# A change to a kernel

A Trainium2 kernel in raw Bass. Each change is traced through the code before it is run; then its result is given, and at the end why.

## The inputs

From the reference program:

~~~python
D_MODEL = 1024
BATCH = 1
SEQ = 512
DEPTH = 1
RWKV_HEADS = 8
RWKV_HEAD_DIM = 64
RWKV_DIM = RWKV_HEADS * RWKV_HEAD_DIM
RWKV_W_LORA = 64
RWKV_A_LORA = 64
RWKV_G_LORA = 128
RWKV_GN_EPS = 64e-5
MLA_HEADS = 8
MLA_Q_LORA = 256
MLA_KV_LORA = 128
MLA_NOPE_DIM = 64
MLA_ROPE_DIM = 32
MLA_V_DIM = 64
MLA_DIM = MLA_HEADS * MLA_V_DIM
ROPE_BASE = 10000.0
DIFF_HEADS = 4
DIFF_QK_DIM = 64
DIFF_V_DIM = 2 * DIFF_QK_DIM
DIFF_DIM = DIFF_HEADS * DIFF_V_DIM
REL_BUCKETS = 32
REL_MAX_DISTANCE = 128
D_FF = 2816
CONV_WIDTH = 3
N_BRANCHES = 3
Q_BLOCK = 128
NORM_EPS = 1e-6
RWKV_COLS = 3 * RWKV_DIM + RWKV_W_LORA + RWKV_A_LORA + RWKV_G_LORA
MLA_COLS = MLA_Q_LORA + MLA_KV_LORA + MLA_ROPE_DIM
DIFF_COLS = 2 * (DIFF_HEADS * 2 * DIFF_QK_DIM) + DIFF_DIM
GATE_COLS = N_BRANCHES * D_MODEL
IN_COLS = RWKV_COLS + MLA_COLS + DIFF_COLS + GATE_COLS
IN_SPLITS = (RWKV_COLS, RWKV_COLS + MLA_COLS, RWKV_COLS + MLA_COLS + DIFF_COLS)
DEPTH_2 = 2
HEAD_DIM = 64
NSA_HEADS = 8
def setup_inputs(seed=0):
    out = dict(first_inputs(seed))
    for name, value in second_inputs(seed + 1).items():
        if name != "x":
            out[name + "_2"] = value
    return out
def setup_inputs(seed=0):
    import zlib
    import numpy as np
    out = dict(_drawn_inputs(seed))
    spreads = {}
    factors = {'b_gate': 2.701,
     'rwkv_w2': 42.75,
     'rwkv_a0': 5.14,
     'rwkv_k_k': 21.028,
     'rwkv_k_a': 3.632,
     'rwkv_ln_w': 15.892,
     'rwkv_ln_b': 42.897,
     'mla_q_norm': 8.0,
     'mla_kv_norm': 8.0,
     'diff_subln': 12.096,
     'ffn_conv_b': 12.802,
     'cmp_pe_2': 8.0,
     'gm_ln_g_2': 4.086,
     'gm_ln_b_2': 4.77,
     'gm_bs_2': 3.224,
     'norm_ffn': 5.568}
    for name, (base, spread) in spreads.items():
        noise = np.random.default_rng([zlib.crc32(name.encode()), seed]).standard_normal(out[name].shape)
        drawn = base * np.exp(spread * noise) if base else spread * noise
        out[name] = jnp.asarray(drawn.astype(out[name].dtype))
    for name, factor in factors.items():
        out[name] = (out[name] * factor).astype(out[name].dtype)
    return out
~~~

## The kernel

This version passes the check below. Parts that the changes do not touch are left out, as marked.

~~~python
import itertools
import math
from contextlib import ExitStack
import numpy as np
import concourse.bass as bass
from concourse import mybir
F32 = mybir.dt.float32
F32R = mybir.dt.float32r
BF16 = mybir.dt.bfloat16
I32 = mybir.dt.int32
ALU = mybir.AluOpType
ACT = mybir.ActivationFunctionType
AX = mybir.AxisListType.X
MUL, ADD, SUB, MAX = ALU.mult, ALU.add, ALU.subtract, ALU.max
# ... lines 15 to 18 left out
NST = 5
NWS = 3
HID = 11
# ... lines 22 to 24 left out
GC = math.sqrt(2.0 / math.pi)
def c128(start):
    return np.arange(start, start + 128)
# ... lines 28 to 70 left out
    at, off = 0, {}
# ... lines 72 to 86 left out
    def __init__(self, nc, ctx, known):
        self.nc, self.ctx = nc, ctx
        self.known = known
        self.at = {}
        self.sems = {}
        self.value = {}
# ... lines 93 to 104 left out
class Side:
    def __init__(self, points, eng, engine_sem):
        self.points, self.eng, self.engine_sem = points, eng, engine_sem
        points.sem(engine_sem)
        self.passed = {}
# ... lines 110 to 114 left out
        self.points.at[point] = (self.engine_sem, self.points.value[self.engine_sem])
    def wait_ge(self, *point):
        if self.points.known is not None:
            self.reached(*self.points.known[point])
    def own(self):
        self.reached(self.engine_sem, self.points.value[self.engine_sem])
    def reached(self, name, value):
        if value and self.passed.get(name, 0) < value:
            self.passed[name] = value
            self.eng.wait_ge(self.points.sem(name), value)
def fe(cols, name, idx, kt, rows=None):
    return [(name, idx, c128(k * 128) if rows is None else rows[k * 128:(k + 1) * 128], cols) for k in range(kt)]
def finish(steps):
    for _ in steps:
        pass
# ... lines 130 to 134 left out
    for _, n in zip(main, itertools.cycle(pace)):
        for _ in range(n):
            next(side, None)
        yield
    for _ in side:
        yield
def alternate(*gens):
    gens = list(gens)
    while gens:
        for g in list(gens):
            if next(g, gens) is gens:
                gens.remove(g)
            else:
                yield
# ... lines 149 to 165 left out
class Memory:
    def __init__(self, nc, ctx, tag):
        self.nc = nc
        self.at = 16512
# ... lines 170 to 172 left out
        self.kc, self.vec = self.sb("kc", kn), self.sb("vec", vn)
# ... lines 174 to 181 left out
        self.HH, self.HL = self.tiles("HH", 8, F32R), self.tiles("HL", 8, F32R)
        self.nrm_at = self.at
        self.nrm = self.tiles("nrm", 6)
        self.st = [self.sb(f"st{i}", 1024) for i in range(NST)]
        self.wh = [self.sb(f"wh{i}", 1024, F32R) for i in range(NWS)]
        self.wl = [self.sb(f"wl{i}", 1024, F32R) for i in range(NWS)]
        self.base, self.end = self.at, 229312
        top = self.base + (self.end - self.base) // 64 * 64
        self.top = top
        t4 = T * 4
        self.AH, self.AL = self.tiles("AH", 12, F32R, top - 24 * t4), self.tiles("AL", 12, F32R, top - 12 * t4)
# ... lines 193 to 197 left out
        self.rkv, self.rs, self.S, self.U = [], [], [], []
# ... lines 199 to 229 left out
        lo, hi = self.room(self.base), self.room(self.base + 8 * t4)
# ... lines 231 to 236 left out
        r = self.room(self.base + 8 * t4)
        self.cs2 = r("cs2", 1024)
        self.qT, self.ks, self.kw, self.kvc = [r(f"qT{i}", 512) for i in range(4)], r("ks", 512), r("kw", 512), r("gw", 1024)
# ... lines 240 to 242 left out
        self.kcr, self.vcr, self.nst = r("kcr", 32), [r(f"vcr{i}", 64) for i in range(2)], [nst[:, 4 * i:4 * i + 4] for i in range(6)]
        assert r.at[0] <= top - 23 * t4, (r.at[0], top - 23 * t4, self.base, top)
# ... lines 245 to 257 stand in the diff
        self.MGL = self.tiles("mgl", 2, F32R, self.base + 20 * t4) + self.tiles("mgl", 5, F32R, top - 23 * t4) + self.tiles("mgl", 1, F32R, top - 12 * t4)
        self.cw1 = [self.sb(f"cw1{j}", 2048, at=top - n * t4) for j, n in enumerate((23, 12))]
        self.tmp = [t[:, part(h)] for t in self.nrm[3:6] for h in range(2)]
        self.ps = [ctx.enter_context(nc.psum_tensor(f"ps{i}_{tag}", [128, T], F32))[:, :] for i in range(8)]
    def sb(self, name, cols, dt=F32, at=None):
        off = self.at if at is None else at
        size = cols * (2 if dt == BF16 else 4)
        if at is None:
            self.at += (size + 63) // 64 * 64
        return self.nc.alloc_sbuf_tensor_at(name, [128, cols], dt, offset=off).ap()
# ... lines 268 to 276 left out
        take.at = end
# ... lines 278 to 286 left out
        at, n = self.koff[name]
        return self.kc[:, at + a:at + (n if b is None else b)]
    def V(self, name, i):
        at, n = self.voff[name]
# ... lines 291 to 293 left out
        at, n = self.voff[name]
        return self.vec[:, at:at + n]
class Cursor:
    def __init__(self):
        self.at = 0
    def pad(self):
        self.at = (self.at + 7) // 8 * 8
def drawn(gen, side, n):
    for _ in gen:
        for _ in range(n):
            next(side, None)
    for _ in range(n):
# ... lines 306 to 314 left out
class Pe:
    def __init__(self, eng, points, m, specs, banks):
        self.e, self.m, self.w = eng, m, Side(points, eng, "pe_done")
        self.specs, self.banks = specs, banks
        self.cur = Cursor()
# ... lines 320 to 326 stand in the diff
        self.banks[key] = b
        return self.m.ps[b]
# ... lines 329 to 332 left out
    def weights(self, spec):
# ... lines 334 to 338 left out
        cols = slice(j * 128, j * 128 + 128)
# ... lines 340 to 346 left out
    def linear(self, key, specs, hi, lo, ready, ring):
        out = self.bank(key, ring)
        n = len(specs)
        for i, s in enumerate(specs):
            wh, wl, used = self.weights(s)
            if ready:
                self.w.wait_ge(*ready[i])
            self.mm(out, wh, hi[i], i == 0, False)
            self.mm(out, wh, lo[i], False, False)
            end = [key] if i == n - 1 else []
            self.mm(out, wl, hi[i], False, i == n - 1, *end, *used)
# ... lines 358 to 373 stand in the diff
                    self.mm(out[:, tt], wl, hi[i][:, tt], False, i == n - 1, *([key] if h and i == n - 1 else []), *(used if h else []))
                if h == 0 and i == 1:
# ... lines 376 to 381 stand in the diff
        def products(h, some):
            tt, out = part(h), outs[h]
            for i in some:
                if h == 0:
                    blocks.append(self.weights(specs[i]))
                    self.w.wait_ge(*ready[i])
                wh, wl, used = blocks[i]
                self.mm(out[:, tt], wh, hi[i][:, tt], i == 0, False)
                self.mm(out[:, tt], wh, lo[i][:, tt], False, False)
# ... lines 391 to 398 left out
    def wide(self, key, specs, hi, lo, ready, ring, n=512):
        out = [self.bank(key + (tb,), ring) for tb in range(4)]
        for i, (name, idx, rows, cols) in enumerate(specs):
            at = self.cur.at % 8
            for j in range(4):
                wh, wl, used = self.weights((name, idx, rows, cols[j * 128:(j + 1) * 128]))
            s, cc = (self.cur.at - 1) // 8 % NWS, slice(at * 128, at * 128 + n)
            wh, wl = self.m.wh[s][:, cc], self.m.wl[s][:, cc]
# ... lines 407 to 416 left out
    def sums(self, key, i, n, sq, ring=(7,)):
# ... lines 418 to 438 left out
        nrm, ones = self.m.nrm, self.m.C("ones")
# ... lines 440 to 450 left out
    def rwkv_small(self):
        m = self.m
        keys = [("rwkv wg", i) for i in range(2)]
        outs = [self.bank(key, (0, 1)) for key in keys]
        specs = [fe(c128(ct * 128), "w_in", (0,), 8) for ct in (12, 13)]
        for i in range(8):
            self.w.wait_ge("lo", "mix", i)
            for key, out, s in zip(keys, outs, specs):
                wh, wl, used = self.weights(s[i])
# ... lines 460 to 469 left out
    def early(self):
        m = self.m
        base = 1792
        cols = [c128(base + i * 128) for i in range(3)] + [np.tile(np.arange(base + 384, base + 416), 4)]
        keys = [("cq", i) for i in range(3)] + [("kr",)]
        for key, c in zip(keys + [("dqk", i) for i in range(4)], cols + [c128(base + 416 + i * 128) for i in range(4)]):
# ... lines 476 to 490 left out
    def rwkv_front(self, st, q, fill):
# ... lines 492 to 494 left out
        ring, yb = ((2, 3), (4,)) if st == 0 else ((5, 6), (7,))
# ... lines 496 to 506 left out
        w.wait_ge(q, "kk squared")
# ... lines 508 to 580 left out
        ring, yb = ((2, 3), (4,)) if st == 0 else ((5, 6), (7,))
# ... lines 582 to 605 left out
    def rwkv_end(self, st, q):
        m, w, s = self.m, self.w, self.m.rs[st]
        ring = (2, 3) if st == 0 else (5, 6)
# ... lines 609 to 614 left out
        w.wait_ge(q, "y squared")
# ... lines 616 to 640 left out
    def turned(self, b, P, nk, point, rows=128):
        for kt in range(nk):
            t = self.e.transpose(b[0:rows, kt * 128:(kt + 1) * 128], P[:, kt * 128:kt * 128 + rows], self.m.C("ident"))
            if kt == nk - 1:
                t.then_inc(*self.w.done(point))
    def rope(self, key, perm, x, n, ring):
        b = self.bank(("rope", key), ring)
        self.w.wait_ge("rope x", key)
        self.mm(b[:, 0:n], self.m.C(perm), x[:, 0:n], True, True, ("rope", key))
    def diff(self):
        m, w = self.m, self.w
        base = 1792 + 416
        dense = (0, 1, 2, 3)
# ... lines 654 to 668 left out
        def turn(n):
            b = self.bank(("dT", n), (4, 5))
            w.wait_ge("dP", n)
            self.turned(b, m.dP[2 * (n % 4)], n % 4 + 1, ("dT", n))
# ... lines 673 to 694 left out
        for _ in range(6):
# ... lines 696 to 699 left out
    def mla(self):
        m, w = self.m, self.w
        dense = (0, 1, 2, 3)
        qr = [("lo", "q", i) for i in range(2)]
        for t2 in range(2):
            cols = np.concatenate([np.arange(h * 96 + 64, h * 96 + 96) for h in range(4 * t2, 4 * t2 + 4)])
            finish(self.linear(("qr", t2), fe(cols, "mla_w_uq", (0,), 2), m.MH, m.ML, qr, dense))
        for t4 in range(4):
            cols = np.concatenate([np.arange(h * 96, h * 96 + 64) for h in (2 * t4, 2 * t4 + 1)])
# ... lines 709 to 711 left out
        for t4 in range(4):
            cols = np.concatenate([np.arange(h * 128, h * 128 + 64) for h in (2 * t4, 2 * t4 + 1)])
# ... lines 714 to 719 left out
        def scores(k):
            hp, i = divmod(k, 4)
            banks = [self.bank(("mS", 2 * k + p), dense) for p in range(2)]
# ... lines 723 to 730 left out
        def turn(n):
            b = self.bank(("mT", n), (4, 5))
            w.wait_ge("mP", n)
            self.turned(b, m.nrm[n % 6], n % 8 // 2 + 1, ("mT", n))
# ... lines 735 to 747 left out
    def merge_first(self):
        m = self.m
        base = 1792 + 416 + 1536
        dense = (0, 1, 2, 3)
# ... lines 752 to 762 left out
        order = [(br, i) for br, _ in branches for i in range(8)]
# ... lines 764 to 772 left out
        hi, lo = m.merged(key)
# ... lines 774 to 779 left out
    def ffn(self, key, after, up, down):
        m = self.m
        dense = (0, 1, 2, 3, 4)
        for half in range(2):
# ... lines 784 to 794 left out
            for i in range(8):
                specs = [(down[0], down[1], c128((half * HID + j) * 128), c128(i * 128)) for j in range(HID)]
                ready = [("lo", key, "f", half * HID + j) for j in range(HID)]
                if half and i == 7:
                    self.last_linear((key, "down", half, i), specs, m.AH, m.AL, ready, dense, after)
                else:
                    finish(self.linear((key, "down", half, i), specs, m.AH, m.AL, ready, dense))
            self.pad()
    def mixer(self, l):
# ... lines 804 to 830 stand in the diff
                w.wait_ge(key, "cx", j, g)
        x3 = [m.nrm[2 + q].rearrange("p (n r) -> p n r", r=16) for q in range(4)]
# ... lines 833 to 852 stand in the diff
        prow = np.concatenate([np.concatenate([np.arange(64 * i, 64 * i + 64), np.arange(64 * (i + 4), 64 * (i + 4) + 64)]) for i in range(4)])
        finish(self.merge(l, 0, "proj_a_2", prow, m.YR[0:4], m.YR[4:8], [("lo", key, "ya", j) for j in range(4)], (6, 7, 0, 1)))
        self.w.stamp(f"pe merge s{l}1")
        self.back(f"s{l}1", "w_out_2", (l,), (0, 1, 2, 3))
    def nsa(self, l):
        m, w = self.m, self.w
        key = ("mixer", l)
        def scores(k):
            j, i, part = nsa_step(k)
            q = [m.qT[j][pairs_of(g), :] for g in range(2)]
            banks = [self.bank((key, "S", k, g), (0, 1, 2)) for g in range(2)]
# ... lines 864 to 875 left out
        def turn(k):
            j, i, part = nsa_step(k)
            for g in range(2):
                b = self.bank((key, "T", k, g), (3, 4))
                w.wait_ge(key, "P", k, g)
                if part:
                    self.turned(b, m.nP[nsa_item(k, g) % 6], i + 1, (key, "T", k, g))
                else:
                    for i in range(4):
                        t = self.e.transpose(b[0:31, i * 128:(i + 1) * 128], m.cP[g][:, 32 * i:32 * i + 31], m.C("ident"))
                    t.then_inc(*w.done((key, "T", k, g)))
        def values(k):
# ... lines 888 to 892 left out
            if part == 0:
                for g in range(2):
                    self.mm(self.no[pairs_of(g), :], m.vcr[g][0:31, :], m.cPT[g][0:31, :], True, False, (key, "pv", k, g))
# ... lines 896 to 901 left out
        yield from pipeline(36, (values, turn, scores), (4, 3, 0))
    def gated(self, l):
# ... lines 904 to 916 stand in the diff
            b = self.bank((key, "sv", i), (6, 7))
            for n in range(4):
                for p in range(2):
                    g = 2 * i + p
                    self.mm(b[pairs_of(p), n * 128:(n + 1) * 128], m.ugate_v[n][:, 64 * g:64 * g + 64], m.kvc[:, 128 * g:128 * g + 128],
                            True, True, *([(key, "sv", i)] if p == 1 and n == 3 else []))
            yield
        yield from self.merge(l, 1, "proj_b_2", None, m.AH[8:12], m.AL[8:12], [("lo", key, "yb", j) for j in range(4)], (6, 7))
    def gmlp_u(self, l):
        m = self.m
        for i in range(4):
            yield from self.linear((("mixer", l), "u", i), fe(c128(1304 + i * 128), "mix_w_in_2", (l,), 8), m.HH, m.HL, None, (6, 7))
            yield
    def merge(self, l, br, name, rows, hi, lo, ready, ring):
        m = self.m
        key = ("mixer", l)
        za = 1304 + 1024
        for i in range(8):
            yield from self.linear((key, "gate", br, i), fe(c128(za + br * 1024 + i * 128), "mix_w_in_2", (l,), 8), m.HH, m.HL, None, ring)
            yield
            yield from self.linear((key, "br", br, i), fe(c128(i * 128), name, (l,), 4, rows), hi, lo, ready, ring)
            yield
    def program(self):
# ... lines 940 to 972 left out
    p, g = divmod(n, 2)
    return 9 * (p // 8) + p % 8 + 1, g
# ... lines 975 to 983 stand in the diff
    def act(self, out, src, fn, *points, **kw):
        self.e.activation(out, src, fn, **kw).then_inc(*self.w.done(*points))
    def split(self, n):
        if n < self.slabs:
# ... lines 988 to 994 stand in the diff
            if j == 0:
                self.split(n + NWS - 1)
            self.cur.at += 1
            if i % 2 and i < blocks - 1:
                yield
# ... lines 1000 to 1012 left out
        self.act(rs, rs, ACT.Exp, inverse, scale=-0.5)
    def root(self, key, rs, dim=D):
        self.w.wait_ge("sums", key)
        self.inverse_root(rs, self.ps("sums", key), dim, 1e-6, ("inverse std", key), ("free", ("sums", key)))
    def high(self, key, n, tmp, hi, shift=None):
# ... lines 1018 to 1038 left out
        for k, rs, eps in roots:
# ... lines 1040 to 1042 left out
        for k, rs, eps in roots:
            self.act(rs[:, part(h)], rs[:, part(h)], ACT.Exp, ("inverse std", k, h), scale=-0.5)
    def high_halves(self, key, shift=None):
        m, w = self.m, self.w
        group = sums_for(key)
        tmp, hi = m.tmp_of(key), halves(m.HH)
# ... lines 1049 to 1082 left out
    def copy(self, out, key, scale=1.0, n=512, free=True):
        self.w.wait_ge(*key)
        if free:
            self.act(out, self.ps(key)[:, 0:n], ACT.Copy, ("free", key), ("copied", key), scale=scale)
# ... lines 1087 to 1097 left out
            self.act(m.raw[0][:, 1:513], self.ps("rwkv wg", i), ACT.Copy, ("free", ("rwkv wg", i)), ("raw", "wg", i))
# ... lines 1099 to 1103 left out
    def early(self):
        m = self.m
        keys = [("cq", i) for i in range(3)] + [("kr",)]
        for i, key in enumerate(keys + [("dqk", i) for i in range(4)]):
# ... lines 1108 to 1121 left out
    def projected(self, st, hp, i):
# ... lines 1123 to 1125 left out
        order = (0, 1, 2) if hp % 2 == 0 else (1, 2, 0)
        j = order.index(i)
        if j:
            w.wait_ge("raw shifted", hp, order[j - 1])
# ... lines 1130 to 1136 left out
        self.act(dst, self.ps((q, name)), ACT.Copy, ("free", (q, name)), (q, name + " out"))
# ... lines 1138 to 1226 left out
    def rope_x(self, key, src, x, n=512, scale=1.0):
        self.w.wait_ge(*src)
        self.act(x[:, 0:n], self.ps(src)[:, 0:n], ACT.Copy, ("free", src), ("rope x", key), scale=scale)
# ... lines 1230 to 1245 left out
        for tb in range(4):
# ... lines 1247 to 1261 left out
        def turn(n):
            nk = (n % 4 + 1) * 128
            w.wait_ge("dT", n)
            if n >= 4:
                w.wait_ge("dO", n - 4)
            self.act(m.dPT[n % 4][:, 0:nk], self.ps("dT", n)[:, 0:nk], ACT.Copy, ("free", ("dT", n)), ("dPT", n))
# ... lines 1268 to 1293 left out
    def mla(self):
# ... lines 1295 to 1297 left out
        scale = 96 ** -0.5
        for t2 in range(2):
            finish(self.spend(2))
        for t4 in range(4):
            finish(self.spend(2))
            if t4 in (0, 2):
                t2 = t4 // 2
                w.wait_ge("kr turned") if t2 == 0 else w.wait_ge("qr turned", t2 - 1)
                self.rope_x(("qr", t2), ("qr", t2), m.mr, scale=scale)
            self.copy(m.mqn[t4], ("mqn", t4), scale=scale)
        for t4 in range(4):
# ... lines 1309 to 1312 left out
        for tb in range(4):
# ... lines 1314 to 1324 left out
        def turn(n):
            nk = (n % 8 // 2 + 1) * 128
            w.wait_ge("mT", n)
            if n >= 4:
                w.wait_ge("mO", n - 4)
            PT = m.mPT[n % 4]
            self.act(PT[:, 0:nk], self.ps("mT", n)[:, 0:nk], ACT.Copy, ("free", ("mT", n)), ("mPT", n))
# ... lines 1332 to 1336 left out
    def half(self, point, src, hi):
        self.act(hi, src, ACT.Copy, ("hi",) + point)
    def merge_first(self):
        m, w = self.m, self.w
        order = m.o[0:4] + m.o[8:12] + m.o[4:8]
# ... lines 1342 to 1381 left out
        for half in range(2):
# ... lines 1383 to 1432 left out
        for half in range(2):
# ... lines 1434 to 1447 left out
    def mixer(self, l):
        m, w = self.m, self.w
        key = ("mixer", l)
# ... lines 1451 to 1453 left out
        ropes = [("q", i) for i in range(4)] + ["ks", "kw"]
        def rope_x(k):
            if k:
                w.wait_ge("turned", (key, ropes[k - 1]))
# ... lines 1458 to 1470 stand in the diff
                x = m.nrm[2 + 2 * j + g]
# ... lines 1472 to 1491 stand in the diff
        finish(self.merge(l, 0))
        self.back(f"s{l}1")
    def nsa(self, l):
        m, w = self.m, self.w
        key = ("mixer", l)
# ... lines 1497 to 1510 left out
        def turn(k):
            j, i, part = nsa_step(k)
            for g in range(2):
                w.wait_ge(key, "T", k, g)
                if part == 0:
                    if j:
                        w.wait_ge(key, "pv", k - 9, g)
                    self.act(m.cPT[g][0:31, :], self.ps(key, "T", k, g)[0:31, :], ACT.Copy, ("free", (key, "T", k, g)), (key, "PT", k, g))
                    continue
                n, nk = nsa_item(k, g), (i + 1) * 128
                if n >= 4:
                    k4, g4 = nsa_of(n - 4)
                    w.wait_ge(key, "pv", k4, g4)
                self.act(m.nPT[n % 4][:, 0:nk], self.ps(key, "T", k, g)[:, 0:nk], ACT.Copy, ("free", (key, "T", k, g)), (key, "PT", k, g))
        def values(k):
            j = k // 9
            if k % 9 == 8:
                w.wait_ge(key, "pv", k, 1)
                self.act(m.YR[j], self.ps(key, "O", j), ACT.Copy, ("hi", key, "ya", j))
        yield from pipeline(36, (exps, turn, values), (1, 3, 4))
# ... lines 1531 to 1538 stand in the diff
                self.act(m.ugate_v[tb], self.ps(key, "gv", tb), ACT.Square, (key, "v gelu a", tb))
            if tb:
# ... lines 1541 to 1576 stand in the diff
        key = ("mixer", l)
        for i in range(8):
# ... lines 1579 to 1594 left out
    def merged(self, l, i):
        m = self.m
        self.w.wait_ge(("mixer", l), "gated", 0, i)
        self.half(("mg", f"s{l}1", i), m.mg2[i], m.MGH[i])
    def program(self):
# ... lines 1600 to 1616 left out
        self.mixer(0)
# ... lines 1618 to 1620 left out
        self.mixer(1)
        self.swiglu("s11", "out", 1, 2)
# ... lines 1623 to 1630 stand in the diff
    def tt(self, out, a, b, op, *points):
        self.e.tensor_tensor(out, a, b, op).then_inc(*self.w.done(*points))
    def ts(self, out, a, s1, s2, *ops_points):
        n = 1 if s2 is None else 2
# ... lines 1635 to 1637 left out
    def recip(self, out, a, *points):
        self.e.reciprocal(out, a).then_inc(*self.w.done(*points))
# ... lines 1640 to 1646 stand in the diff
            if j == 0:
                self.split(n + NWS - 1)
            self.cur.at += 1
            if i % 2 and i < blocks - 1:
                yield
    def root(self, key):
        self.w.wait_ge("inverse std", key)
    def square_added(self, key, i, at=0):
# ... lines 1655 to 1660 left out
    def scaled(self, key, src, gain, rs, tmp, hi, lo, shift=None):
# ... lines 1662 to 1675 left out
    def scaled_halves(self, key, gain, shift=None):
        m, w = self.m, self.w
        tmp = m.tmp_of(key)
        hi, lo, x, rs = halves(m.HH), halves(m.HL), halves(m.X), halves([m.nrm[2]])
        w.wait_ge("inputs free", sums_for(key))
        for n in range(18):
            if n == 3:
                self.late_half()
            if n < 16:
                if n % 8 == 0:
                    w.wait_ge("inverse std", key, n // 8)
# ... lines 1687 to 1704 left out
            into(7, self.ps(*key, h)[:, part(h)], part(h), ("free", key + (h,)), ("x", after, 7, h))
# ... lines 1706 to 1785 left out
    def bank(self, q, *name):
        self.w.wait_ge(q, *name)
        return self.ps((q,) + name)
# ... lines 1789 to 1881 left out
    def rwkv_end(self, st, q):
# ... lines 1883 to 1888 left out
        w.wait_ge(q, "y std")
# ... lines 1890 to 1915 left out
    def turned(self, key, n, x, tmp, cos, sin, out, *points):
        self.w.wait_ge("rope", key)
        self.tt(tmp[:, 0:n], self.ps("rope", key)[:, 0:n], sin[:, 0:n], MUL, ("free", ("rope", key)))
        self.tt(x[:, 0:n], x[:, 0:n], cos[:, 0:n], MUL)
        self.w.own()
        if out is not None:
            self.tt(out[:, 0:n], x[:, 0:n], tmp[:, 0:n], ADD, ("turned", key), *points)
    def diff(self):
# ... lines 1924 to 1936 left out
        for _ in range(4):
# ... lines 1938 to 1948 left out
        def exps(n):
            h, i = divmod(n, 4)
            nk = (i + 1) * 128
            for mp in range(2):
                P = m.dP[2 * (n % 4) + mp][:, 0:nk]
# ... lines 1954 to 2030 left out
        for t4 in range(4):
# ... lines 2032 to 2035 left out
        for t4 in range(4):
# ... lines 2037 to 2056 left out
    def merge_first(self, fill):
        m, w = self.m, self.w
        order = m.o[0:4] + m.o[8:12] + m.o[4:8]
# ... lines 2060 to 2063 left out
        for br in range(3):
            for i in range(8):
# ... lines 2066 to 2079 left out
                if br == 0 and i % 2:
                    h = i // 2
                    x, rs = order[8 + h], m.nrm[2]
# ... lines 2083 to 2090 left out
    def back(self, key, into, fill=iter(())):
# ... lines 2092 to 2116 left out
        for half in range(2):
# ... lines 2118 to 2157 left out
    def final_norm(self):
        m = self.m
        self.w.wait_ge("inverse std", "fin", 1)
# ... lines 2161 to 2173 left out
        for half in range(2):
# ... lines 2175 to 2188 left out
    def mixer(self, l):
        m, w = self.m, self.w
        key = ("mixer", l)
        self.adanorm(f"m{l}", l, 1)
        w.wait_ge("pe ffn end", f"s{l}0")
        w.wait_ge(key, "rope tables")
        names = [("q", i) for i in range(4)] + ["ks", "kw"]
# ... lines 2196 to 2224 stand in the diff
        finish(self.merge(l, 0))
        w.stamp("merged", f"s{l}1")
        self.back(f"s{l}1", self.gated_into(l, 1))
    def gelu_inner(self, x, bank, squared, point):
        self.w.wait_ge(*squared)
        self.ts(x, x, 0.044715, 1.0, MUL, ADD)
        self.w.own()
        self.tt(x, x, self.ps(bank), MUL, point)
    def gelu_outer(self, x, bank, tanh):
        self.w.wait_ge(*tanh)
        self.stt(x, x, 1.0, self.ps(bank), ADD, MUL, ("free", bank))
    def nsa(self, l):
        m, w = self.m, self.w
        key = ("mixer", l)
# ... lines 2239 to 2257 left out
        def factors(k):
# ... lines 2259 to 2282 left out
            for g in range(2):
                n, at = nsa_item(k, g), 4 * (3 * (j + 4 * g) + part) + i
                P = m.nP[n % 6][:, 0:nk]
# ... lines 2286 to 2288 left out
            if k % 9 == 8:
                self.rest((key, "ya", j), self.ps(key, "O", j), m.YR[j], m.YR[4 + j], ("free", (key, "O", j)))
        yield from pipeline(36, (exps, factors, values), (1, 2, 4))
# ... lines 2292 to 2306 stand in the diff
            b4 = m.nrm[5][:, 128 * i:128 * i + 128].unsqueeze(1).to_broadcast([128, 4, 128])
            self.tt(y.rearrange(r4, n=4), self.ps(key, "sv", i).rearrange(r4, n=4), b4, ADD, ("free", (key, "sv", i)))
            w.own()
            self.stt(y, y, 0.5, m.ugate[i], MUL, MUL, (key, "y", i))
            yield
        for j in range(4):
            self.rest((key, "yb", j), m.yT[j], m.AH[8 + j], m.AL[8 + j])
        yield from self.merge(l, 1)
    def gmlp_u(self, l):
        m = self.m
        key = ("mixer", l)
        for i in range(4):
            yield from self.spend(8)
# ... lines 2320 to 2331 stand in the diff
            self.e.tensor_reduce(sm[:, one], vg[tb], AX, ADD).then_inc(*w.done())
            w.own()
            self.ts(mn[:, one], sm[:, one], -1.0 / 512, None, MUL)
            w.own()
            self.ts(vg[tb], vg[tb], mn[:, one], None, ADD, (key, "v centred", tb))
            yield
# ... lines 2338 to 2357 stand in the diff
        for i in range(8):
            g = m.nrm[i % 2]
# ... lines 2360 to 2378 left out
    def program(self):
# ... lines 2380 to 2409 left out
        for h in range(2):
            w.wait_ge("inverse std", "out", h)
# ... lines 2412 to 2416 left out
class Pool:
    def __init__(self, eng, points, m, dram):
        self.e, self.m, self.d, self.w = eng, m, dram, Side(points, eng, "pool_done")
# ... lines 2420 to 2436 left out
    def mixer(self, l):
        m, w = self.m, self.w
        key = ("mixer", l)
# ... lines 2440 to 2456 left out
    def program(self):
# ... lines 2458 to 2484 left out
class Sp:
    def __init__(self, eng, points, m, slabs, dram, wst):
        self.e, self.m, self.slabs, self.d, self.wst, self.w = eng, m, slabs, dram, wst, Side(points, eng, "sp_done")
    def program(self):
        m, w = self.m, self.w
        for i in range(8):
            self.e.dma_start(m.X[i], self.d["xT"][i]).then_inc(*w.landed(f"x_load{i}", ("x", i)))
        for n in range(self.slabs):
            if n >= NST:
                w.wait_ge("lo", n - NST)
            self.e.dma_start(m.st[n % NST], self.wst[n]).then_inc(*w.landed(f"slab_load{n % NST}", ("slab", n)))
        for i in range(8):
            w.wait_ge("y", i)
            self.e.dma_start(self.d["out"][i], m.X[i]).then_inc(*w.landed("out_store", ("out", i)))
        w.wait_ge("out", 7)
def program(nc, drams, known, tag):
    with ExitStack() as ctx:
        m = Memory(nc, ctx, tag)
        points = Points(nc, ctx, known)
        specs, banks = [], {}
        block = ctx.enter_context(nc.Block())
# ... lines 2506 to 2514 stand in the diff
            slabs = (len(specs) + 7) // 8
            wst = drams.get("wst")
            if wst is None:
                wst = nc.dram_tensor("wst", (slabs, 128, 1024), F32, kind="ExternalInput").ap()
            Sp(eng, points, m, slabs, drams, wst).program()
# ... lines 2520 to 2525 left out
def pack_weights(specs, inputs):
    n = (len(specs) + 7) // 8
    out = np.zeros((n, 128, 8, 128), np.float32)
    for i, s in enumerate(specs):
        if s is None:
            continue
        name, idx, rows, cols = s
# ... lines 2533 to 2541 left out
def lay_out(inputs):
# ... lines 2543 to 2554 left out
    before = np.concatenate([np.zeros((1, 4), np.float32), a["rel_bias"][:-1]])
# ... lines 2556 to 2564 left out
def kernel(**inputs):
# ... lines 2566 to 2573 left out
    known, specs = program(dry, declare(dry, arrays), None, "dry")
# ... lines 2575 to 2580 left out
~~~

## The check

Each version is built for the chip and then run in the instruction-level simulator with its race detector on. The run must end, and the outputs must be finite and agree with the reference within bounds. A version can fail by a data race, a semaphore race, a deadlock, NaN or inf, wrong values, a read of memory that it has not written, or a refusal by the build. The simulator fills memory that was never written with NaN and refuses most reads of bytes that still belong to an earlier tile. The race detector takes semaphore waits and drains, with what follows from them, as order. Queue order serves between TensorE's matmuls and transposes, except in the row-tile case below; on another engine it does not order a compute instruction's write after an earlier compute instruction's read, whatever the distance. It also counts as data races, when nothing orders them, two engines on one PSUM bank and 32-partition quadrant, reads included; two matmuls from different row tiles of one tiling mode into one bank and quadrant; and two Pool instructions in which different Q7 cores both read or both write the same 16 partitions, the cores being counted from each operand's start partition. A wait on an engine's compute instruction covers its earlier compute instructions. Most reads of SBUF or PSUM bytes last written under another tensor's name are refused, padding included.

## Change 1, to the kernel above

~~~diff
--- before.py
+++ after.py
@@ -245,13 +245,15 @@
         self.nP = self.tiles("nP", 5, at=top - 23 * t4)
         ug = self.tiles("ug", 6, at=top - 18 * t4)
         self.cos2, self.sin2 = self.cs2[:, 0:512], self.cs2[:, 512:1024]
-        self.ugate, self.ugate_v = ug[0:4], ug[4:6] + [self.cos2, self.sin2]
+        self.ugate = ug[0:4]
+        self.ugate_v = ug[4:6] + [self.sb(f"ugv{i}", 512, at=self.base + i * t4) for i in (2, 6)]
         self.nPT = self.tiles("nPT", 4, at=top - 12 * t4)
         self.nP += self.tiles("nP", 1, at=top - 8 * t4)
         self.mg2 = [ug[0], ug[1], self.cos2, self.sin2, self.kvc[:, 0:512], self.kvc[:, 512:1024]] + self.tiles("mg2", 2, at=top - 7 * t4)
         self.yT = self.tiles("yT", 4, at=top - 4 * t4)
         c = self.sb("cmp", 512, at=top - 5 * t4)
         self.cP, self.gates = [c[:, 128 * g:128 * g + 128] for g in range(2)], c[:, 256:352]
+        self.vst = [c[:, 384 + 4 * i:388 + 4 * i] for i in range(4)]
         self.cst = [[c[:, 352 + 12 * g + 4 * i:356 + 12 * g + 4 * i] for i in range(3)] for g in range(2)]
         self.cPT = [self.sb("cPT", 512, at=self.base + i * t4) for i in (7, 3)]
         self.MGH = self.tiles("mgh", 6, F32R, self.base + 10 * t4) + self.tiles("mgh", 2, F32R, self.base + 18 * t4)
@@ -320,7 +322,8 @@
         self.turn, self.holds = {}, {}
     def bank(self, key, ring):
         i = self.turn[ring] = self.turn.get(ring, -1) + 1
-        b = ring[i % len(ring)]
+        return self.claim(key, ring[i % len(ring)])
+    def claim(self, key, b):
         if b in self.holds:
             self.w.wait_ge("free", self.holds[b])
         self.holds[b] = key
@@ -358,16 +361,22 @@
             if i % 2 and not end:
                 yield
     def three_linear(self, keys, specs, hi, lo, norm, ring):
-        outs = [self.bank(key, ring) for key in keys]
+        at = (self.turn.get(ring, -1) + 1) % len(ring)
+        order = sorted(ring[at:] + ring[:at], key=lambda b: b == self.late)[:3]
+        self.turn[ring] = ring.index(order[2])
+        outs = []
         n = len(specs[0])
         blocks = []
         for h in range(2):
             tt = part(h)
             for i in range(n):
                 self.w.wait_ge("lo", norm, n * h + i)
-                for k, (key, out) in enumerate(zip(keys, outs)):
+                for k, key in enumerate(keys):
                     if h == 0:
+                        if i == 0:
+                            outs.append(self.claim(key, order[k]))
                         blocks.append(self.weights(specs[k][i]))
+                    out = outs[k]
                     wh, wl, used = blocks[i * len(keys) + k]
                     self.mm(out[:, tt], wh, hi[i][:, tt], i == 0, False)
                     self.mm(out[:, tt], wh, lo[i][:, tt], False, False)
@@ -376,6 +385,7 @@
                     self.squares_right(sums_for(norm))
     def last_linear(self, key, specs, hi, lo, ready, ring, after):
         outs = [self.bank(key + (h,), ring) for h in range(2)]
+        self.late = self.banks[key + (1,)]
         n = len(specs)
         first = -self.cur.at % 8
         blocks = []
@@ -804,27 +814,32 @@
         m, w = self.m, self.w
         key = ("mixer", l)
         nm = ("mix_w_in_2", (l,))
-        dense = (0, 1, 2, 3)
-        ropes = []
-        def lin(name, cols, ring=dense):
-            finish(self.linear((key, name), fe(cols, *nm, 8), m.HH, m.HL, None, ring))
-            self.rope((key, ropes.pop(0)), "perm64", m.nrm[0], 512, (4, 5))
+        dense, wide, turns = (0, 1, 2), (4, 5, 6, 7), (3,)
+        def turn(name):
+            self.rope((key, name), "perm64", m.nrm[0], 512, turns)
+        def lin(name, cols, before=None):
+            line = self.linear((key, name), fe(cols, *nm, 8), m.HH, m.HL, None, dense)
+            next(line)
+            if before is not None:
+                turn(before)
+            finish(line)
         qcols = [np.concatenate([np.arange(64 * i, 64 * i + 64), np.arange(64 * (i + 4), 64 * (i + 4) + 64)]) for i in range(4)]
         self.three_linear([(key, ("q", i)) for i in range(3)], [fe(qcols[i], *nm, 8) for i in range(3)], m.HH, m.HL, f"m{l}", dense)
-        ropes += [("q", i) for i in range(4)] + ["ks"]
+        vw = [(*nm, c128(i * 128), np.arange(1304 + 512, 1304 + 1024)) for i in range(8)]
+        for k, _ in enumerate(self.wide((key, "gv"), vw, m.HH, m.HL, None, wide)):
+            if k in (0, 2, 4):
+                turn(("q", k // 2))
+        kv = 512
         lin(("q", 3), qcols[3])
-        kv = 512
-        for name, j in (("ks", 2), ("kw", 4)):
-            lin(name, c128(kv + j * 128))
-        for j in range(2):
-            lin(("c", j), c128(kv + j * 128), (6, 7))
+        lin("ks", c128(kv + 256), ("q", 3))
+        lin("kw", c128(kv + 512), "ks")
+        lin(("c", 0), c128(kv), "kw")
+        lin(("c", 1), c128(kv + 128))
         cols = np.concatenate([c128(kv + 3 * 128), c128(kv + 5 * 128), np.arange(1280, 1304), np.full(232, -1)])
-        v = self.wide((key, "v"), [(*nm, c128(i * 128), cols) for i in range(8)], m.HH, m.HL, None, dense, n=280)
-        for _ in range(4):
+        v = self.wide((key, "v"), [(*nm, c128(i * 128), cols) for i in range(8)], m.HH, m.HL, None, wide, n=280)
+        for _ in range(3):
             next(v)
-        self.rope((key, "kw"), "perm64", m.nrm[0], 512, (4, 5))
-        finish(v)
-        b = self.bank((key, "c1"), (4, 5))
+        b = self.bank((key, "c1"), dense)
         for j in range(2):
             w.wait_ge(key, "cw1", j)
             for g in range(2):
@@ -833,20 +848,22 @@
         for i in range(16):
             for q in range(4):
                 self.mm(b[32 * q:32 * q + 32, 0:128], x3[q][:, :, i], m.cw1[q // 2][:, 128 * i:128 * i + 128], i == 0, i == 15, *([(key, "c1")] if i == 15 and q == 3 else []))
-        b = self.bank((key, "cT"), (6,))
+        next(v)
+        b = self.bank((key, "cT"), dense)
         w.wait_ge(key, "ch")
         self.e.transpose(b[:, 0:128], m.nrm[0][:, 0:128], m.C("ident")).then_inc(*w.done((key, "cT")))
+        next(v)
         w.wait_ge(key, "hT")
         hT = [m.nrm[1][:, 32 * q:32 * q + 31] for q in range(4)]
-        b = self.bank((key, "kc"), (7,))
+        b = self.bank((key, "kc"), dense)
         for g in range(2):
             self.mm(b[pairs_of(g), 0:31], m.w2[0], hT[g], True, True, *([(key, "kc")] if g else []))
         for g in range(2):
-            b = self.bank((key, "vc", g), (4, 5))
+            b = self.bank((key, "vc", g), dense)
             self.mm(b[0:31, 0:64], hT[2 + g], m.w2[1], True, True, (key, "vc", g))
-        self.rope((key, "kc"), "perm64", m.kcr, 31, (6,))
-        vw = [(*nm, c128(i * 128), np.arange(1304 + 512, 1304 + 1024)) for i in range(8)]
-        finish(self.wide((key, "gv"), vw, m.HH, m.HL, None, (3, 4, 5, 7)))
+        next(v)
+        self.rope((key, "kc"), "perm64", m.kcr, 31, turns)
+        finish(v)
         w.wait_ge(key, "heads act")
         w.wait_ge(key, "heads dve")
         finish(weave(self.nsa(l), self.gated(l), NSA_PACE))
@@ -904,13 +921,9 @@
         m, w = self.m, self.w
         key = ("mixer", l)
         nm = ("mix_w_in_2", (l,))
-        u = self.gmlp_u(l)
-        for _ in range(4):
-            next(u)
-            yield
-        for _ in range(6):
-            yield
-        yield from alternate(u, iter(range(7)))
+        yield from alternate(self.gmlp_u(l), iter(range(7)))
+        for _ in range(5):
+            yield
         w.wait_ge(key, "tril")
         w.wait_ge(key, "gv normed")
         for i in range(4):
@@ -975,9 +988,14 @@
 def mla_item(n):
     hp, r = divmod(n, 8)
     return 2 * hp + r % 2, r // 2
+def split_columns(tile, narrow):
+    return tile.rearrange("p (k c) -> p k c", k=2)[:, :, 0:280] if narrow else tile
+def narrow_slabs(specs):
+    return {i // 8 for i, s in enumerate(specs) if s is not None and s[3][-1] < 0}
 class Act:
-    def __init__(self, eng, points, m, slabs, banks):
+    def __init__(self, eng, points, m, slabs, banks, narrow):
         self.e, self.m, self.w = eng, m, Side(points, eng, "act_done")
+        self.narrow = narrow
         self.cur, self.slabs, self.banks = Cursor(), slabs, banks
     def ps(self, *key):
         return self.m.ps[self.banks[key if len(key) > 1 or isinstance(key[0], str) else key[0]]]
@@ -988,7 +1006,8 @@
             self.w.wait_ge("slab", n)
             if n >= NWS:
                 self.w.wait_ge("used", n - NWS)
-            self.act(self.m.wh[n % NWS], self.m.st[n % NST], ACT.Copy, ("hi", n))
+            wh, st = (split_columns(a, n in self.narrow) for a in (self.m.wh[n % NWS], self.m.st[n % NST]))
+            self.act(wh, st, ACT.Copy, ("hi", n))
     def spend(self, blocks):
         for i in range(blocks):
             n, j = divmod(self.cur.at, 8)
@@ -1458,13 +1477,22 @@
             else:
                 w.wait_ge("lo", f"m{l}", 15)
             self.rope_x((key, ropes[k]), (key, ropes[k]), m.nrm[0], scale=0.125 if k < 4 else 1.0)
+        gate_values = self.gate_values(l)
         finish(self.spend(8))
-        for k in range(4):
+        for k in range(3):
             finish(self.spend(8))
+            rope_x(k)
+        finish(self.spend(8))
+        finish(self.spend(8))
+        for k in range(3, 6):
+            finish(self.spend(8))
+            next(gate_values)
+            next(gate_values)
             rope_x(k)
         for j in range(2):
             finish(self.spend(8))
-            rope_x(4 + j)
+            next(gate_values)
+            next(gate_values)
             w.wait_ge(key, ("c", j))
             b = self.ps(key, ("c", j))
             for g in range(2):
@@ -1472,20 +1500,23 @@
                 self.act(x[0:64, :], b[pairs_of(g), :], ACT.Copy)
                 self.act(x[64:128, 496:512], b[pairs_of(g), 496:512], ACT.Copy)
                 self.act(x[64:128, 0:496], b[pairs_of(g), 16:512], ACT.Copy, (key, "cx raw", j, g), *([("free", (key, ("c", j)))] if g else []))
-        finish(self.spend(32))
+        finish(self.spend(8))
+        finish(gate_values)
+        finish(self.spend(8))
+        w.wait_ge(key, "c1")
+        w.wait_ge("turned", (key, "kw"))
+        self.act(m.nrm[0][:, 0:128], self.ps(key, "c1")[:, 0:128], ACT.Silu, ("free", (key, "c1")), (key, "ch"))
+        finish(self.spend(8))
+        self.rope_x((key, "kc"), (key, "kc"), m.kcr, n=31)
+        for g in range(2):
+            w.wait_ge(key, "vc", g)
+            self.act(m.vcr[g][0:31, :], self.ps(key, "vc", g)[0:31, 0:64], ACT.Copy, ("free", (key, "vc", g)))
+        finish(self.spend(8))
         for tb in range(4):
             b = self.ps(key, "v", tb)
             w.wait_ge(key, "v", tb)
             self.act(m.Vs[tb][:, 0:256], b[:, 0:256], ACT.Copy)
             self.act(m.gates.rearrange("p (h t) -> p h t", t=4)[:, :, tb], b[:, 256:280], ACT.Sigmoid, ("free", (key, "v", tb)))
-        w.wait_ge(key, "c1")
-        w.wait_ge("turned", (key, "kw"))
-        self.act(m.nrm[0][:, 0:128], self.ps(key, "c1")[:, 0:128], ACT.Silu, ("free", (key, "c1")), (key, "ch"))
-        for g in range(2):
-            w.wait_ge(key, "vc", g)
-            self.act(m.vcr[g][0:31, :], self.ps(key, "vc", g)[0:31, 0:64], ACT.Copy, ("free", (key, "vc", g)))
-        self.rope_x((key, "kc"), (key, "kc"), m.kcr, n=31)
-        finish(self.spend(32))
         self.w.stamp(key, "heads act")
         w.wait_ge(key, "heads dve")
         finish(weave(self.nsa(l), self.gated(l), NSA_PACE))
@@ -1531,8 +1562,28 @@
     def gated(self, l):
         m, w = self.m, self.w
         key = ("mixer", l)
-        yield
-        yield
+        for _ in range(4):
+            yield
+        yield from alternate(self.gmlp_u(l), iter(range(7)))
+        for i in range(9):
+            yield
+        w.wait_ge(key, "y", 3)
+        for j in range(4):
+            self.half((key, "yb", j), m.yT[j], m.AH[8 + j])
+        yield from self.merge(l, 1)
+    def gmlp_u(self, l):
+        m, w = self.m, self.w
+        key = ("mixer", l)
+        for i in range(4):
+            yield from self.spend(8)
+            w.wait_ge(key, "u", i)
+            self.act(m.ugate[i], self.ps(key, "u", i), ACT.Square, (key, "u gelu a", i))
+            yield
+            w.wait_ge(key, "u gelu b", i)
+            self.act(m.ugate[i], m.ugate[i], ACT.Tanh, (key, "u gelu c", i), scale=GC)
+    def gate_values(self, l):
+        m, w = self.m, self.w
+        key = ("mixer", l)
         for tb in range(5):
             if tb < 4:
                 w.wait_ge(key, "gv", tb)
@@ -1541,36 +1592,13 @@
                 w.wait_ge(key, "v gelu b", tb - 1)
                 self.act(m.ugate_v[tb - 1], m.ugate_v[tb - 1], ACT.Tanh, (key, "v gelu c", tb - 1), scale=GC)
             yield
-        yield from alternate(self.gmlp_u(l), self.layer_norm(l))
-        for i in range(4):
-            yield
-        w.wait_ge(key, "y", 3)
-        for j in range(4):
-            self.half((key, "yb", j), m.yT[j], m.AH[8 + j])
-        yield from self.merge(l, 1)
-    def gmlp_u(self, l):
-        m, w = self.m, self.w
-        key = ("mixer", l)
-        for i in range(4):
-            yield from self.spend(8)
-            w.wait_ge(key, "u", i)
-            self.act(m.ugate[i], self.ps(key, "u", i), ACT.Square, (key, "u gelu a", i))
-            yield
-            w.wait_ge(key, "u gelu b", i)
-            self.act(m.ugate[i], m.ugate[i], ACT.Tanh, (key, "u gelu c", i), scale=GC)
-    def layer_norm(self, l):
-        m, w = self.m, self.w
-        key = ("mixer", l)
-        st = m.nrm[1][:, 160:176]
         for tb in range(4):
             w.wait_ge(key, "v centred", tb)
             w.own()
-            self.act(m.nrm[4], m.ugate_v[tb], ACT.Square, (key, "v squared", tb), accum_out=st[:, 8 + tb:9 + tb])
+            self.act(m.yT[0], m.ugate_v[tb], ACT.Square, (key, "v squared", tb), accum_out=m.vst[2][:, tb:tb + 1])
             yield
         w.wait_ge(key, "v var")
-        self.act(st[:, 12:16], st[:, 12:16], ACT.Sqrt, (key, "v std"))
-        yield
-        yield
+        self.act(m.vst[3], m.vst[3], ACT.Sqrt, (key, "v std"))
         yield
     def merge(self, l, br):
         m, w = self.m, self.w
@@ -1623,8 +1651,9 @@
         self.square_half("out", 1)
         self.root_half("out", 1)
 class Dve:
-    def __init__(self, eng, points, m, slabs, banks):
+    def __init__(self, eng, points, m, slabs, banks, narrow):
         self.e, self.m, self.w = eng, m, Side(points, eng, "dve_done")
+        self.narrow = narrow
         self.cur, self.slabs, self.banks = Cursor(), slabs, banks
     def ps(self, *key):
         return self.m.ps[self.banks[key if len(key) > 1 or isinstance(key[0], str) else key[0]]]
@@ -1640,7 +1669,8 @@
     def split(self, n):
         if n < self.slabs:
             self.w.wait_ge("hi", n)
-            self.tt(self.m.wl[n % NWS], self.m.st[n % NST], self.m.wh[n % NWS].bitcast(F32), SUB, ("lo", n))
+            wl, st, wh = (split_columns(a, n in self.narrow) for a in (self.m.wl[n % NWS], self.m.st[n % NST], self.m.wh[n % NWS].bitcast(F32)))
+            self.tt(wl, st, wh, SUB, ("lo", n))
     def spend(self, blocks):
         for i in range(blocks):
             n, j = divmod(self.cur.at, 8)
@@ -2196,29 +2226,39 @@
         outs = m.qT + [m.ks, m.kw]
         def turned(k):
             self.turned((key, names[k]), 512, m.nrm[0], m.nrm[1], m.cos2, m.sin2, outs[k])
+        gate_values = self.gate_values(l)
         finish(self.spend(8))
         finish(self.spend(8))
         for k in range(3):
             finish(self.spend(8))
             turned(k)
+        finish(self.spend(8))
+        for k in range(3, 6):
+            finish(self.spend(8))
+            if k > 3:
+                turned(k - 1)
+            next(gate_values)
+            next(gate_values)
         for j in range(2):
             finish(self.spend(8))
-            turned(3 + j)
+            if j == 0:
+                turned(5)
+            next(gate_values)
+            next(gate_values)
             w.wait_ge(key, "cw1", j)
             for g in range(2):
                 x3 = m.nrm[2 + 2 * j + g].rearrange("p (n r) -> p n r", r=16)
                 w.wait_ge(key, "cx raw", j, g)
                 self.tt(x3, x3, m.pe_[j].unsqueeze(1).to_broadcast([128, 32, 16]), ADD, (key, "cx", j, g))
-        spent = self.spend(32)
-        for _ in range(4):
-            next(spent)
-        turned(5)
-        finish(spent)
+        finish(self.spend(8))
+        finish(gate_values)
+        finish(self.spend(8))
         w.wait_ge(key, "cT")
         self.e.tensor_copy(m.nrm[1][:, 0:128], self.ps(key, "cT")[:, 0:128]).then_inc(*w.done(("free", (key, "cT")), (key, "hT")))
         tc = m.nrm[1][:, 128:160]
+        finish(self.spend(8))
         self.turned((key, "kc"), 31, m.kcr, tc, m.C("ccos"), m.C("csin"), m.kcr)
-        finish(self.spend(32))
+        finish(self.spend(8))
         w.stamp(key, "heads dve")
         w.wait_ge(key, "heads act")
         finish(weave(self.nsa(l), self.gated(l), NSA_PACE))
@@ -2292,15 +2332,11 @@
     def gated(self, l):
         m, w = self.m, self.w
         key = ("mixer", l)
-        yield
-        yield
-        for tb in range(5):
-            if tb < 4:
-                self.gelu_inner(m.ugate_v[tb], (key, "gv", tb), (key, "v gelu a", tb), (key, "v gelu b", tb))
-            if tb:
-                self.gelu_outer(m.ugate_v[tb - 1], (key, "gv", tb - 1), (key, "v gelu c", tb - 1))
+        for _ in range(4):
             yield
         yield from alternate(self.gmlp_u(l), self.layer_norm(l))
+        for i in range(5):
+            yield
         for i in range(4):
             y, r4 = m.yT[i], "p (n t) -> p n t"
             w.wait_ge(key, "sv", i)
@@ -2320,12 +2356,17 @@
             self.gelu_inner(m.ugate[i], (key, "u", i), (key, "u gelu a", i), (key, "u gelu b", i))
             yield
             self.gelu_outer(m.ugate[i], (key, "u", i), (key, "u gelu c", i))
-    def layer_norm(self, l):
+    def gate_values(self, l):
         m, w = self.m, self.w
         key = ("mixer", l)
-        st = m.nrm[1][:, 160:176]
-        sm, mn, va, rs = (st[:, 4 * i:4 * i + 4] for i in range(4))
+        sm, mn, va, rs = m.vst
         vg = m.ugate_v
+        for tb in range(5):
+            if tb < 4:
+                self.gelu_inner(vg[tb], (key, "gv", tb), (key, "v gelu a", tb), (key, "v gelu b", tb))
+            if tb:
+                self.gelu_outer(vg[tb - 1], (key, "gv", tb - 1), (key, "v gelu c", tb - 1))
+            yield
         w.own()
         for tb in range(4):
             one = slice(tb, tb + 1)
@@ -2338,20 +2379,26 @@
         w.wait_ge(key, "v squared", 3)
         self.ts(rs, va, 1.0 / 512, 4e-6, MUL, ADD, (key, "v var"))
         yield
+        w.wait_ge(key, "v std")
+        self.recip(rs, rs)
+    def layer_norm(self, l):
+        m, w = self.m, self.w
+        key = ("mixer", l)
+        rs, vg = m.vst[3], m.ugate_v
+        yield
         w.wait_ge(key, "gws")
         gw3 = m.kvc.rearrange("p (g t) -> p g t", g=8)
         self.tt(gw3, gw3, m.C("triu").unsqueeze(1).to_broadcast([128, 8, 128]), MUL, (key, "tril"))
-        w.wait_ge(key, "v std")
-        self.recip(rs, rs)
-        w.own()
+        yield
         w.wait_ge(key, "ln")
         for tb in range(4):
             one = slice(tb, tb + 1)
+            w.own()
             self.stt(vg[tb], vg[tb], rs[:, one], m.nrm[2], MUL, MUL)
             w.own()
             self.tt(vg[tb], vg[tb], m.nrm[3], ADD, *([(key, "gv normed")] if tb == 3 else []))
-            if tb % 2:
-                yield
+            yield
+        yield
     def merge(self, l, br):
         m, w = self.m, self.w
         key = ("mixer", l)
@@ -2506,9 +2553,9 @@
         def tensor(eng):
             Pe(eng, points, m, specs, banks).program()
         def scalar(eng):
-            Act(eng, points, m, (len(specs) + 7) // 8, banks).program()
+            Act(eng, points, m, (len(specs) + 7) // 8, banks, narrow_slabs(specs)).program()
         def vector(eng):
-            Dve(eng, points, m, (len(specs) + 7) // 8, banks).program()
+            Dve(eng, points, m, (len(specs) + 7) // 8, banks, narrow_slabs(specs)).program()
         def gpsimd(eng):
             Pool(eng, points, m, drams).program()
         def sync(eng):
~~~

### Trace

1. The diff, in order.
 - Memory: `ugate_v[2:4]` leaves `cos2`/`sin2` for new tensors `ugv2`, `ugv6` at base+2·t4 and base+6·t4; `vst` is four 4-column views of `cmp`, columns 384 to 399.
 - Pe `bank` is split into `bank` and `claim`; `three_linear` claims banks late, in an order putting `self.late` last; `last_linear` sets `self.late`.
 - Pe `mixer`: dense ring (0,1,2), ropes on bank 3, wide products on 4 to 7; "gv" moves directly behind q0..q2, and "v" is interleaved with the compression.
 - Pe `gated`: new yields.
 - `split_columns`, `narrow_slabs`: narrow slabs split only 2×280 columns, on Act and Dve.
 - Act and Dve `mixer`: reordered around `gate_values`, which takes the gelu and statistics out of `gated`; scratch becomes `yT[0]` and `vst`.
 - Dve's `layer_norm` keeps the "tril" product and the scaling, and Act's is removed; `gated` yields change; constructors get `narrow`.

2. `vst` in `cmp`. `cP` uses 0..255, `gates` 256..351, `cst` ends at 352+12+8+4=376. `vst` is 384+4·3+4=400 at most, below 512. Each view is written before its first read: `sm` by the reduce, `mn` by `ts`, `va` by Act's `accum_out`, `rs` by `ts`. Disjoint and defined.

3. `yT[0]` as Square scratch. It sits at top-4·t4, which is AL[8], last read by the feed-forward matmuls. Act's first write there follows `wait_ge(key, "gv", tb)`, a Pe point issued after that feed-forward. `cmp` ends at top-4·t4 and `cw1[1]` ends at top-8·t4, so neither overlaps. The four Squares rewrite one tile, each behind `w.own()`. Dve's later write of `yT[0]` follows its own `w.wait_ge(key, "v squared", 3)`. Ordered.

4. Does anything live in base+2 and base+6? `cPT` already uses base+7 and base+3, consistent with an eight-tile `YR` at base whose last pair is written last; the `YR` definition is left out. Under that reading `ugv2` and `ugv6` are `YR[2]` and `YR[6]`. They are written at NSA k=26, after Pe's "pv" 26, `values` being four steps late (main step about 30). Pe's `sv` products come at gated steps 29 to 32 (step 5's count). NSA_PACE is left out; about 80 side steps over about 40 main steps gives two per step, so `sv` is near main step 16. Act's write waits for a Pe point behind these reads, and the first write of each new tensor is Act's Square before Dve reads it. Earlier Dve readers are covered through gv, which waited for "lo" of slabs split inside this mixer.

5. Yield counts. Pe `gmlp_u`: 3+1 per i, 16, plus 7 from `iter(range(7))`: 23; plus 5 = 28 before `sv`; four more = 32. Dve: 4+16+7 (`layer_norm` yields 1+1+4+1)+5 = 32, then four y steps = 36. Act: 4+23+9 = 36. Dve reaches the scaling well before the side step where Pe waits "gv normed", so no reversed dependence.

6. Slab count. Pe uses slabs 0..2 (q0..q2), 3..6 (gv), 7 q3, 8 ks, 9 kw, 10 c0, 11 c1, 12..15 (v): 16. Act spends 1+3+2+3+2+4=15 and Dve 2+3+1+3+2+4=15; the old code had 15 on each too, the norm supplying the remaining one. Call the spends e=1..15; spend e splits slab e+2 and waits "used" e-1.

7. Deadlock, first trips. e=1 splits 3, e=2 splits 4, then `rope_x(0)`. Pe's `turn(("q", 0))` follows gv's first yield, slab 3. Dve splits 5 at e=3, then `turned(0)`; Act e=3 then `rope_x(1)` waits for it. Pe turns q1 at k=2 (slab 4), q2 at k=4 (slab 5, split at e=3). Act e=4 needs used 3, finished before k=2. No cycle. The yield line of `wide` is left out; six explicit `next(v)` need at least six yields, as one per row block would give.

8. Middle trips. Act e=5, 6 split 7, 8; e=7 waits used 6, the end of gv. Two `next(gate_values)`: Square 0, Square 1, then Tanh 0 after Dve's inner 0. Dve runs inner 0, inner 1, outer 0, after e=7. Act `rope_x(3)` needs q3 (slab 7) and turned q2 (Dve after e=5). Pe turns q3 halfway through ks (slab 8, split at e=6). At e=8 Dve does `turned(3)` before inner 2; Act's Tanh 2 waits for it, but `rope_x(3)` was already issued. At e=9 Dve's `turned(4)` needs kw's first blocks, slab 9, split at e=7. At e=10 `turned(5)` needs c0's first blocks, slab 10, split at e=8. All are available.

9. `gate_values` counts. Act yields 5+4+1=10, Dve 5+4+1=10; `next` is called twice in each of five places, 10. No StopIteration. The final `finish` gives Dve `recip(rs, rs)` after "v std", and Act's Sqrt was issued at j=1. `layer_norm` has `w.own()` before the first `stt`, covering the recip.

10. Last trips. Pe: three `next(v)` use slabs 12, 13 (13 split at e=11); banks 4..7 are freed by the four `gelu_outer`. The c1 products wait cx; then i=3 finishes slab 13; then Pe waits "ch". Act e=13 needs used 12, then Silu, then e=14 needs used 13: already issued before Pe blocks. Dve e=12, 13 split 14, 15, then copies hT. Pe i=5 finishes slab 14 before the kc rope, so Act e=15 passes after the vc copies. Slab 15 was split at e=13. The chain ends.

11. Dense banks: after three claims, q3, ks, kw, c0, c1, "c1", cT, kc, vc0, vc1 rotate over three banks. Each claim waits for the holder three back: c0 is freed by `rope_x(3)`, cT by c0's copies, vc1 by Dve's hT copy. All are released before Pe blocks on them. Bank 3 is freed by each `turned`.

12. `self.late`: could it stall `three_linear`? Its release is `late_half` at n==3 in Dve, which needs only the finished last_linear. `self.late` is set before any printed `three_linear`. Closed.

13. Narrow slabs: cols are 128+128+24+232=512, so j=2 and j=3 end in -1. Every group before is a multiple of 8 blocks, so at is 0 or 4 and `at * 128 + n` reads 0..279 or 512..791, exactly what `[:, :, 0:280]` writes. Stale columns are unread. The patterns of the narrow split, partitions and two free dims, are legal for Act's `activation` and Dve's `tensor_tensor`; step 1 inside runs.

14. PSUM sharing: Act's Square and Dve's inner read one gv bank, ordered by "v gelu a"; Tanh reads SBUF. The Trainium skill's PSUM page makes even two reads of one bank and quadrant collide; the point prevents that. Rope scratch `nrm[0]`, `nrm[1]` reuse runs through "turned" and "rope x", and `ch` waits turned kw before Silu rewrites `nrm[0]`.

15. Pool's loads of gws and ln are left out, unchanged, and every printed point the diff touches still exists. Nothing found fails. The riskiest access is `ugv2`/`ugv6` in the `YR` area, closed as far as printed by Pe's order of `sv` before "pv" 26. The forecast is a pass, with residual doubt about the hidden base area.

Verdict before the run: it passes the check (chance of passing: 77 in 100).

### Result

The version passed the check. It also gave the right result on a Trainium2 chip.

## Why change 1 passed

A near version deadlocked:

~~~text
DeadlockException: Deadlock detected!
simulate(): machine quiescent with 65 timeline(s) still parked — deadlock:
  core 0 I-20941: parked on SemWait { wait: SyncWait { sync_type: semaphore, id: 100, ant_name: Some("pe_done"), wait_mode: sem_ge_imm, wait_value: Some(899), wait_reg: None }, receive_overhead_ns: 8 }
  core 0 I-26119: parked on SemWait { wait: SyncWait { sync_type: semaphore, id: 103, ant_name: Some("act_done"), wait_mode: sem_ge_imm, wait_value: Some(1022), wait_reg: None }, receive_overhead_ns: 7 }
[cut]
~~~

From that version to this one:

~~~diff
--- before.py
+++ after.py
@@ -923,4 +923,6 @@
         nm = ("mix_w_in_2", (l,))
         yield from alternate(self.gmlp_u(l), iter(range(7)))
+        for _ in range(5):
+            yield
         w.wait_ge(key, "tril")
         w.wait_ge(key, "gv normed")
@@ -1564,5 +1566,5 @@
             yield
         yield from alternate(self.gmlp_u(l), iter(range(7)))
-        for i in range(4):
+        for i in range(9):
             yield
         w.wait_ge(key, "y", 3)
@@ -2334,4 +2336,6 @@
             yield
         yield from alternate(self.gmlp_u(l), self.layer_norm(l))
+        for i in range(5):
+            yield
         for i in range(4):
             y, r4 = m.yT[i], "p (n t) -> p n t"
~~~

The weak place is the weave of `nsa` and `gated`: Pe, Act and Dve each interleave the two by counted yields, so a side wait can block the main steps another engine needs.

Pe's `sv` claims alternate over ring `(6, 7)`. The second takes the bank of u 3, freed by Dve's last `gelu_outer`, which waits for Act's Tanh. Both run in side step 4+23+1 = 28. The added `for _ in range(5)` in Pe's `gated` puts the `sv` claims in steps 29 to 32, the second in 30. In the near version they fell in 24 to 27, the second in 25, three steps before its release.

Pe, stopped there, issues no further `nsa` turns. Act's `turn` has delay 3, like Pe's, so Act one main step on waits for a transpose Pe has not reached; the Tanh behind it never comes. The message fits: one instruction parked on `pe_done` 899 (likely Act), one on `act_done` 1022 (likely Dve, for the Square before that Tanh). It does not name the pair, and `NSA_PACE` is left out.

The deciding rule comes from the code. The Act and Dve yields shift those engines alike. In the kernel before the change, Pe's second `sv` claim and Dve's last `gelu_outer` both fell in step 31.

The trace in hindsight. The forecast was right, but the step that should have decided it, 5, compared only "gv normed" (Dve step 16) with Pe's wait. Its counts 28, 32 and 36 recount correctly. Its "so no reversed dependence" holds for that wait but is false for the weave: Pe's third `sv` claim, step 31, waits for Dve's y 0, step 33. That release needs no new Act instruction, which likely lets it pass. Ring (6, 7) was never tested against the last `gelu_outer`, so step 15's "riskiest access" is misplaced: the near run puts the danger in the yields before `sv`. Step 4 guessed the pace and the `YR` layout, step 7 the yields of `wide`, step 12 the body of `late_half`. Step 8's "halfway through ks" is false, though harmless: `next(line)` stops at the first yield of `linear`, at `i` = 1, after two of eight blocks, in the same slab. The run settles the doubt over `ugv2` and `ugv6` for this schedule.

To carry over. When work moves out of generators woven by yield counts, recount on every engine the side step of each bank claim against the step of the release it waits for, and include the third engine that release depends on.
